# A change to a kernel

A Trainium2 kernel in Tile. Each change is traced through the code before it is run; then its result is given, and at the end why.

## The inputs

From the reference program:

~~~python
D_MODEL = 1024
BATCH = 1
SEQ = 512
DEPTH = 2
GRID_W = 64
CTX_LEN = 256
N_HEADS = 16
HEAD_DIM = D_MODEL // N_HEADS
NA_ROWS = 8
NA_COLS = 16
CONV_WIDTH = 3
FFN_HIDDEN = -(-8 * D_MODEL // (3 * 256)) * 256
EPS = 1e-6
NEG_INF = -1e30
kernel_name = "hybrid_conv_natten_prefix_dit"
_drawn_inputs = setup_inputs
def setup_inputs(seed: int = 0) -> dict:
    key = jax.random.key(seed)
    ks = jax.random.split(key, 18)
    D = D_MODEL
    n_conv = (DEPTH + 1) // 2
    n_attn = DEPTH // 2
    def nrm(k, shape):
        return jax.random.normal(k, shape, jnp.float32)
    def lin(k, shape, fan_in, gain=1.0):
        return nrm(k, shape) * (gain * fan_in ** -0.5)
    def norm_gain(k, shape):
        return 1.0 + 0.05 * nrm(k, shape)
    return {
        "x": nrm(ks[0], (BATCH, SEQ, D)),
        "c": nrm(ks[1], (BATCH, D)),
        "ctx": nrm(ks[2], (BATCH, CTX_LEN, D)),
        "c_ctx": nrm(ks[3], (D,)),
        "w_ada": lin(ks[4], (DEPTH, D, 6 * D), D, 0.5),
        "b_ada": 0.02 * nrm(ks[5], (DEPTH, 6 * D)),
        "norm_mix": norm_gain(ks[6], (DEPTH, D)),
        "norm_ffn": norm_gain(ks[7], (DEPTH, D)),
        "conv_w_in": lin(ks[8], (n_conv, D, 3 * D), D),
        "conv_w": lin(ks[9], (n_conv, CONV_WIDTH, D), CONV_WIDTH),
        "conv_w_out": lin(ks[10], (n_conv, D, D), D),
        "attn_w_qkv": lin(ks[11], (n_attn, D, 3 * D), D),
        "attn_q_norm": norm_gain(ks[12], (n_attn, HEAD_DIM)),
        "attn_k_norm": norm_gain(ks[13], (n_attn, HEAD_DIM)),
        "attn_rpb": 0.02 * nrm(ks[14], (n_attn, N_HEADS, 2 * NA_ROWS - 1, 2 * NA_COLS - 1)),
        "attn_w_out": lin(ks[15], (n_attn, D, D), D),
        "ffn_w_in": lin(ks[16], (DEPTH, D, 2 * FFN_HIDDEN), D),
        "ffn_w_out": lin(ks[17], (DEPTH, FFN_HIDDEN, D), FFN_HIDDEN),
    }
def setup_inputs(seed=0):
    import zlib
    import numpy as np
    out = dict(_drawn_inputs(seed))
    spreads = {}
    factors = {'ctx': 2.89, 'norm_ffn': 2.809, 'attn_q_norm': 8.0, 'attn_k_norm': 8.0, 'attn_rpb': 200.0}
    for name, (base, spread) in spreads.items():
        noise = np.random.default_rng([zlib.crc32(name.encode()), seed]).standard_normal(out[name].shape)
        drawn = base * np.exp(spread * noise) if base else spread * noise
        out[name] = __import__('jax').numpy.asarray(drawn.astype(out[name].dtype))
    for name, factor in factors.items():
        out[name] = (out[name] * factor).astype(out[name].dtype)
    return out
~~~

## The kernel

This version passes the check below. Parts that the changes do not touch are left out, as marked.

~~~python
from contextlib import ExitStack, nullcontext
import numpy as np
import concourse.bass as bass
import concourse.tile as tile
from concourse import mybir
from concourse._compat import with_exitstack
F32 = mybir.dt.float32
F32R = mybir.dt.float32r
AF = mybir.ActivationFunctionType
ALU = mybir.AluOpType
AX = mybir.AxisListType
P = 128
D = 1024
KT = D // P
NX = 512
NC = 256
NH = 16
HD = 64
HID = 2816
HT = HID // P
EPS = 1e-6
BIG = 1e30
V_BADA, V_NMIX, V_NFFN, V_CONV, V_C, V_CC, V_QN, V_KN = 0, 96, 112, 128, 152, 160, 168, 169
V_N = 170
C_ID, C_IND, C_SEL, C_MASK = 0, 128, 160, 288
MASK_AT = {0: (0, 192), 1: (192, 256), 2: (192, 256), 3: (448, 192)}
C_N = C_MASK + 640
# ... lines 28 to 44 left out
):
    nc = tc.nc
    const = ctx.enter_context(tc.tile_pool(name="const", bufs=1))
    xr = ctx.enter_context(tc.tile_pool(name="xr", bufs=1))
    hx = ctx.enter_context(tc.tile_pool(name="hx", bufs=1))
    wp = ctx.enter_context(tc.tile_pool(name="wp", bufs=3))
    nrm = ctx.enter_context(tc.tile_pool(name="nrm", bufs=2))
    psum = ctx.enter_context(tc.tile_pool(name="psum", bufs=1, space=bass.MemoryType.PSUM))
    rings, turn = {}, {}
    def deal(**uses):
        rings.clear()
        rings.update(uses)
    def bank(use, name):
        ring = rings[use]
        turn[use] = turn.get(use, -1) + 1
        return psum.tile([P, 512], F32, name=name, tag=f"b{ring[turn[use] % len(ring)]}")
    vt = const.tile([P, V_N], F32, name="vt")
    nc.sync.dma_start(out=vt, in_=vec)
    ct = const.tile([P, C_N], F32, name="ct")
# ... lines 64 to 66 left out
    sel = const.tile([P, P], F32R, name="sel")
    nc.vector.tensor_copy(out=sel, in_=ct[:, C_SEL:C_SEL + P])
    ones = const.tile([P, 32], F32, name="ones")
    nc.vector.memset(ones, 1.0)
    ones2 = const.tile([P, 2, 32], F32, name="ones2")
# ... lines 72 to 74 left out
    eps = const.tile([P, 1], F32, name="eps")
    nc.vector.memset(eps, EPS)
    pick = const.tile([P, 4, P], F32, name="pick")
# ... lines 78 to 80 left out
    cs = const.tile([P, KT, 32], F32, name="cs")
# ... lines 82 to 84 left out
    mod = [const.tile([P, 2, 48], F32, name=f"mod{i}") for i in range(2)]
    gains = {(0, 0): const.tile([P, 2, KT], F32, name="gain00")}
    x_t = [xr.tile([P, NX], F32, name=f"x{f}") for f in range(KT)]
    cc = [xr.tile([P, NX], F32, name=f"c{f}", tag=f"o{f}") for f in range(KT // 2)]
    c_t = [cc[f % 4][:, f // 4 * NC:(f // 4 + 1) * NC] for f in range(KT)]
    class Group:
        def __init__(self, key, tiles, cond, c0, n):
            self.key, self.cond, self.c0, self.n = key, cond, c0, n
            self.tiles = [t[:, c0:c0 + n] for t in tiles]
        def of(self, operand):
            return [[t[:, self.c0:self.c0 + self.n] for t in part] for part in operand]
    X, C = Group("x", x_t, 0, 0, NX), Group("c", c_t, 1, 0, NC)
    XA, XB = Group("x", x_t, 0, 0, NX // 2), Group("x", x_t, 0, NX // 2, NX // 2)
    FULL = {"x": X, "c": C}
    def in_order(inst):
        return tc.keep_in_program_order(inst)
    def load_set():
        return tc.keep_in_program_order(nc.scalar.add_instruction(mybir.InstLoadActFuncSet(
            name=nc.get_next_instruction_name(), engine=mybir.EngineType.Activation, act_func_set_id=6)))
    def behind(inst, prev):
        tc.add_manual_dep(inst, prev.name, mybir.DependencyInfo(
            mybir.DependencyClass.NoSync, mybir.DependencyReason.DATA), reason="order")
    def split(hi, lo, src, after=None, ordered=False):
        pinned = in_order if ordered else lambda m: m
        a = pinned(nc.scalar.copy(out=hi, in_=src))
        b = pinned(nc.vector.tensor_tensor(out=lo, in0=src, in1=hi.bitcast(F32), op=ALU.subtract))
        if after is not None:
            behind(a.ins, after[0])
            behind(b.ins, after[1])
    hold = {}
    class Stream:
        def __init__(self, items, ahead=1):
            self.items, self.ahead, self.i, self.done, self.blocks = items, ahead, 0, [], {}
            self.hold = dict(hold)
            hold.clear()
        def _emit(self):
            key, half, src, nk, wide = self.items[len(self.done)]
            if key not in self.blocks:
                raw = wp.tile([P, 2048], F32, name="raw", tag="raw")
# ... lines 124 to 128 left out
            wh = wp.tile([P, 8 * P], F32R, name="wh", tag="wh")
            wl = wp.tile([P, 8 * P], F32R, name="wl", tag="wl")
# ... lines 131 to 133 left out
            self.done.append([(wh_v[:, k, :], wl_v[:, k, :]) for k in range(nk)])
        def next(self):
            while len(self.done) < min(len(self.items), self.i + 1 + self.ahead):
                self._emit()
            w = self.done[self.i]
            self.done[self.i] = None
            self.i += 1
            return w
    def block(key, w, r0, nk, c0):
        src = w[r0:r0 + nk * P, c0:c0 + 256].rearrange("(k p) c -> p k c", p=P)
        return [(key, half, src, nk, 256) for half in range(2)]
    def single(key, w, r0, nk, c0):
        return [(key, 0, w[r0:r0 + nk * P, c0:c0 + P].rearrange("(k p) c -> p k c", p=P), nk, P)]
    def mm3_steps(outs, ws, hi, lo, step=0, first=True, last=True):
        nk = len(hi)
        for k in range(nk):
# ... lines 150 to 161 left out
    mm3_steps.begun, mm3_steps.pin, mm3_steps.pin_all = [], False, False
    def mm3(outs, ws, hi, lo, hooks=None, first=True, last=True):
        mm3_steps.begun = []
        for k in mm3_steps(outs, ws, hi, lo, 1 if hooks else 0, first, last):
            if hooks and k in hooks:
                hooks[k]()
                mm3_steps.pin = True
    class Ada:
        def __init__(self, pool):
            self.pool = pool
            self.steps = [(i, q, half) for i in range(2) for q in range(4 if i == 0 else 0, 12) for half in range(2)]
            self.pos, self.todo = 0, None
        def first_load(self, k0, n, part):
            nk = 8 // n
            raw = wp.tile([P, 2048], F32, name="raw", tag="raw")
            raw = raw.rearrange("p (k w c) -> p k w c", k=nk, w=2)
            for w in range(2):
                c0 = w * D + k0 * P
                in_order(nc.sync.dma_start(
                    out=raw[:, :, w, :], in_=w_ada[0, part * nk * P:(part + 1) * nk * P, c0:c0 + n * P].rearrange(
                        "(k p) c -> p k c", p=P)))
            return raw
        def first_sum(self, n, part, raw, between=None):
            nk, wd = 8 // n, n // 2 * P
            if part == 0:
                self.ps = bank("ada", "ada_ps")
            for j in range(4):
                for k in range(part * nk, part * nk + nk):
                    kk = k - part * nk
                    if between is not None and j == 2 and kk == 0:
                        between()
                    in_order(nc.tensor.matmul(
                        self.ps[32 * j:32 * j + 32, :wd], cs[:, k, :], raw[:, kk, j // 2, j % 2 * wd:(j % 2 + 1) * wd],
                        start=(k == 0), stop=(k == KT - 1)))
        def first_finish(self, k0, n):
            wd = n // 2 * P
            row = nrm.tile([P, 512], F32, name="row", tag="row", bufs=1)
# ... lines 199 to 204 left out
            def cols(v):
                return v.rearrange("p (w k) -> p w k", w=2)[:, :, k0:k0 + n].rearrange("p w (j s) -> p w j s", j=2)
# ... lines 207 to 212 left out
        def step(self, n=1):
            for _ in range(n):
                if self.pos < len(self.steps):
                    self._step(*self.steps[self.pos])
                    self.pos += 1
        def _step(self, i, q, half):
            raw = wp.tile([P, 2048], F32, name="raw", tag="raw")
# ... lines 220 to 223 left out
            if half == 0:
                self.flush()
                self.acc = [self.pool.tile([P, 512], F32, name=f"aa{c}", tag=f"aa{c}", bufs=1) for c in range(1 + both)]
            for kk in range(4):
                k = half * 4 + kk
                for c in range(1 + both):
# ... lines 230 to 239 left out
                    else:
                        pr = nrm.tile([P, 512], F32, name="pr", tag="t")
# ... lines 242 to 259 left out
        def finish(self, i, g):
            row = nrm.tile([P, 512], F32, name="row", tag="row", bufs=1)
# ... lines 262 to 276 left out
            gt = const.tile([P, 2, KT], F32, name=f"gain{i}{which}")
# ... lines 278 to 282 left out
    def modv(i, cond, which, f):
        return mod[i][:, cond, which * 8 + f:which * 8 + f + 1]
    def newton(v, y):
        nc.vector.tensor_tensor(out=v, in0=v, in1=y, op=ALU.mult)
        nc.vector.scalar_tensor_tensor(out=v, in0=v, scalar=-0.5, in1=y, op0=ALU.mult, op1=ALU.mult)
        return nc.vector.scalar_tensor_tensor(out=y, in0=v, scalar=1.5, in1=y, op0=ALU.add, op1=ALU.mult)
    def rsqrt(v, y):
        nc.scalar.activation(out=y, in_=v, func=AF.Ln)
        nc.scalar.activation(out=y, in_=y, func=AF.Exp, scale=-0.5)
        newton(v, y)
    def operand(key):
        n = FULL[key].n
        return [[hx.tile([P, n], F32R, name=f"h{key}{part}{f}", tag=f"h{key}{part}{f}") for f in range(KT)]
                for part in "hl"]
    class Norm:
        def __init__(self, grp, i, which, slot, apart=1):
            self.grp, self.i, self.which, self.slot, self.apart, self.parts = grp, i, which, slot, apart, []
            self.a = nrm.tile([P, grp.n], F32, name=f"acc{slot}", tag=f"acc{slot}", bufs=1)
            self.bc, self.done = None, {}
        def square(self, f, eng):
# ... lines 303 to 309 left out
            sq = nrm.tile([P, NX], F32, name="sq", tag="sq")[:, :n]
# ... lines 311 to 318 left out
        def stats(self, use="mm", ordered=True, urgent=False):
            ch = self.grp.n // 4
            v = nrm.tile([P, P], F32, name="v", tag="v", bufs=1)[:, :ch]
            self.y = nrm.tile([P, P], F32, name="y", tag="y", bufs=1)[:, :ch]
            with tc.high_priority() if urgent else nullcontext():
                st = bank(use, "st")
                for p, part in enumerate([self.a] + self.parts):
                    for j in range(4):
                        m = nc.tensor.matmul(st[32 * j:32 * j + 32, 0:ch], ones, part[:, j * ch:(j + 1) * ch],
                                             start=(p == 0), stop=(p == self.apart))
                        if ordered:
                            tc.keep_in_program_order(m)
                nc.vector.tensor_scalar(out=v, in0=st[:, 0:ch], scalar1=1.0 / D, scalar2=EPS,
                                        op0=ALU.mult, op1=ALU.add)
                nc.scalar.activation(out=self.y, in_=st[:, 0:ch], func=AF.Ln, scale=1.0 / D, bias=eps)
                e = nc.scalar.activation(out=self.y, in_=self.y, func=AF.Exp, scale=-0.5)
                self.ready = (e.ins, newton(v, self.y).ins)
        def spread(self, use="mm", ordered=True):
            ch = self.grp.n // 4
            self.bc = bank(use, "bc")
            for j in range(4):
                m = nc.tensor.matmul(self.bc[:, j * ch:(j + 1) * ch], pick[:, j, :], self.y, start=True, stop=True)
                if ordered:
                    tc.keep_in_program_order(m)
        def apply(self, out, use="mm", ordered=True, urgent=False, tiles=range(KT)):
            grp, i, which = self.grp, self.i, self.which
            n, cond = grp.n, grp.cond
            his, los = grp.of(out)
            with tc.high_priority() if urgent else nullcontext():
                if self.bc is None:
                    self.spread(use, ordered)
                bc = self.bc
                for f in tiles:
                    t = nrm.tile([P, NX], F32, name="t", tag="t")[:, :n]
                    sh = modv(i, cond, 3 * which, f)
                    nc.vector.scalar_tensor_tensor(out=t, in0=grp.tiles[f], scalar=gains[(i, which)][:, cond, f:f + 1],
                                                   in1=bc[:, :n], op0=ALU.mult, op1=ALU.mult)
                    a = nc.scalar.activation(out=his[f], in_=t, func=AF.Identity, bias=sh)
                    b = nc.vector.scalar_tensor_tensor(out=los[f], in0=t, scalar=sh, in1=his[f].bitcast(F32),
                                                       op0=ALU.add, op1=ALU.subtract)
                    self.done[f] = (a.ins, b.ins)
    def residual_tile(i, gate, f, grp, w, src, norm, hooks=None):
        hi, lo = grp.of(src)
        ps = bank("mm", "ps")[:, :grp.n]
        mm3([ps], [w], hi, lo, hooks)
        residual_add(i, gate, f, grp, ps, norm)
    def residual_add(i, gate, f, grp, ps, norm):
        nc.vector.scalar_tensor_tensor(out=grp.tiles[f], in0=ps, scalar=modv(i, grp.cond, gate, f),
                                       in1=grp.tiles[f], op0=ALU.mult, op1=ALU.add)
        if norm is not None:
            norm.square(f, nc.gpsimd)
    def residual(stream, i, gate, groups, srcs, norms=None, out=None, use="ada"):
        tail = 2 if len(groups) == 2 and norms else 0
        ws = {}
        for f in range(KT):
            ws[f] = stream.next()
            for g, grp in enumerate(groups):
                if g == 0 or f < KT - tail:
                    residual_tile(i, gate, f, grp, ws[f], srcs[g], norms and norms[g])
        if not tail:
            return
        mm3_steps.pin_all = True
        for f, hooks in ((KT - 2, {5: lambda: norms[0].stats(use, urgent=True)}), (KT - 1, {3: lambda: norms[0].spread(use)})):
            residual_tile(i, gate, f, groups[1], ws[f], srcs[1], norms[1], hooks)
        mm3_steps.pin_all = False
        norms[0].apply(out, use, urgent=True)
        hold.update({1: norms[0].ready, 2: norms[0].done[3]})
    def swiglu(tmp, ap_, i, groups, hs, chunks, ada=None, begin=None, norms=None, out=None, end=None):
        w_in, w_out = ffn_w_in[i], ffn_w_out[i]
        items, t0 = [], 0
        for ci, n_t in enumerate(chunks):
            for pr in range(n_t // 2):
                c = (t0 + 2 * pr) * P
                g = block(((ci, pr), "g"), w_in, 0, KT, c)
                u = block(((ci, pr), "u"), w_in, 0, KT, HID + c)
                items += [g[0], u[0], g[1], u[1]]
            for fp in range(KT // 2):
# ... lines 396 to 398 left out
        def gate(g, pg, pu, srcs):
            n = groups[g].n
            sg = tmp.tile([P, NX], F32, name="sg", tag="ta")[:, :n]
            nc.scalar.activation(out=sg, in_=pg[:, :n], func=AF.Silu)
            nc.vector.tensor_tensor(out=sg, in0=pu[:, :n], in1=sg, op=ALU.mult)
            ah = ap_.tile([P, n], F32R, name=f"ah{g}", tag=f"ah{g}")
            al = ap_.tile([P, n], F32R, name=f"al{g}", tag=f"al{g}")
            split(ah, al, sg)
            srcs[g][0].append(ah)
            srcs[g][1].append(al)
        for ci, n_t in enumerate(chunks):
            srcs = [([], []) for _ in groups]
            tt = 0
            if ci == 0 and begin is not None:
                ws = [st.next() for _ in range(2)]
                pss, prev = {}, {}
                def in_turn(g):
                    for m in mm3_steps.begun if g in prev else ():
                        behind(m, prev[g])
                    prev[g] = mm3_steps.last
                for g, sub, hooks, hooks3 in begin:
                    c0, c1 = sub.c0, sub.c0 + sub.n
                    if g not in pss:
                        pss[g] = [bank("mm", "ps") for _ in range(3)]
                    mm3_steps.pin_all = c0 == 0 and g == 0
                    mm3([p[:, c0:c1] for p in pss[g][:2]], ws[:2], *sub.of(hs[g]), hooks)
                    mm3_steps.pin_all = False
                    in_turn(g)
                    if c1 == groups[g].n:
                        gate(g, pss[g][0], pss[g][1], srcs)
                    if c0 == 0:
                        if len(ws) < 3:
                            ws.append(st.next())
                        grp = groups[g]
                        if grp.n == sub.n:
                            mm3([pss[g][2][:, :grp.n]], [ws[2]], *grp.of(hs[g]), hooks3)
                if begin[0][1].n < groups[0].n:
                    mm3([pss[0][2]], [ws[2]], *groups[0].of(hs[0]))
                if ada is not None:
                    ada.flush()
                wu = st.next()
                for g, grp in enumerate(groups):
                    pu = bank("mm", "ps")
                    mm3([pu[:, :grp.n]], [wu], *grp.of(hs[g]))
                    gate(g, pss[g][2], pu, srcs)
                tt = 2
                if ada is not None:
                    ada.step(2)
            while tt < n_t:
                wg, wu = st.next(), st.next()
                for g, grp in enumerate(groups):
                    pg, pu = bank("mm", "ps"), bank("mm", "ps")
                    hi, lo = grp.of(hs[g])
                    mm3([pg[:, :grp.n]], [wg], hi, lo)
                    if ada is not None and g == 0 and tt > 2:
                        ada.flush()
                    mm3([pu[:, :grp.n]], [wu], hi, lo)
# ... lines 456 to 458 left out
                tt += 1
            last = ci == len(chunks) - 1
            if last and end is not None:
                norms, out = end()
            residual(st, i, 5, groups, srcs, norms if last else None, out)
    deal(mm=list(range(6)), aux=[6], ada=[7])
    with ExitStack() as l0:
        tmp = l0.enter_context(tc.tile_pool(name="tmp0", bufs=2))
        ap0 = l0.enter_context(tc.tile_pool(name="ap0", bufs=8))
        ada = Ada(tmp)
        load_set()
        nX, nC = Norm(X, 0, 0, 0), Norm(C, 0, 0, 1)
        w_in = conv_w_in[0]
        items = []
        for pr in range(1, KT // 2):
            c, u, b = [block((pr, part), w_in, 0, KT, part * D + pr * 256) for part in (1, 2, 0)]
            items += [c[0], u[0], b[0], c[1], u[1], b[1]]
        for pr in range(KT // 2):
            items += block((("o", pr), ""), conv_w_out[0], 0, KT, pr * 256)
        st = Stream(items)
        hs = [operand("x"), operand("c")]
        groups = [X, C]
        srcs = [([], []), ([], [])]
        def conv(g, grp, f, pc, pu, pb):
            n, pad = grp.n, 8 if g == 0 else 1
            cg = tmp.tile([P, NX], F32, name="cg", tag="ta")[:, :n]
            nc.scalar.copy(out=cg, in_=pc)
            z = tmp.tile([P, NX + 16], F32, name="z", tag="tb")[:, :n + 2 * pad]
            nc.vector.tensor_tensor(out=z[:, pad:pad + n], in0=pu, in1=cg, op=ALU.mult)
            nc.gpsimd.memset(z[:, 0:1], 0.0)
            nc.gpsimd.memset(z[:, n + 2 * pad - 1:n + 2 * pad], 0.0)
            if g == 0:
                nc.gpsimd.tensor_copy(out=z[:, 1:8], in_=z[:, pad + n - 8:pad + n - 1])
                nc.gpsimd.tensor_copy(out=z[:, pad + n:pad + n + 7], in_=z[:, pad + 1:pad + 8])
            wv = [vt[:, V_CONV + j * KT + f:V_CONV + j * KT + f + 1] for j in range(3)]
            a = tmp.tile([P, NX], F32, name="a", tag="ta")[:, :n]
# ... lines 495 to 499 left out
            ah = ap0.tile([P, n], F32R, name=f"ah{g}", tag=f"ah{g}")
            al = ap0.tile([P, n], F32R, name=f"al{g}", tag=f"al{g}")
            split(ah, al, a)
            srcs[g][0].append(ah)
            srcs[g][1].append(al)
        def first_weights(q, j):
            part = (1, 2, 0)[j]
            if q < 2:
                raw = wp.tile([P, 8 * P], F32, name="fraw", tag="wh" if q == 0 else "wl")
            elif j == 2:
                raw = tmp.tile([P, 512], F32, name="fraw", tag=f"aa{q - 2}", bufs=1)
            elif q == 2:
                raw = tmp.tile([P, NX], F32, name="fraw", tag="ta")
            else:
                raw = tmp.tile([P, NX + 16], F32, name="fraw", tag="tb")
# ... lines 515 to 518 left out
            if q < 2:
                wh, wl = (ap0.tile([P, NX], F32R, name=nm, tag=nm) for nm in ("ah0", "al0"))
            else:
                if q == 2:
                    late[j] = [wp.tile([P, 8 * P], F32R, name=nm, tag=nm) for nm in ("wh", "wl")]
# ... lines 524 to 539 left out
        mm3_steps.pin_all = True
# ... lines 541 to 564 left out
            def products(j, hooks=None):
                w = [half[k0:k0 + 2] for half in ws[j]]
                mm3(pss[j], w, *[part[k0:k0 + 2] for part in hs[0]], hooks, q == 0, q == 3)
# ... lines 568 to 577 left out
        mm3_steps.pin_all = False
        nC.apply(hs[1], urgent=True)
# ... lines 580 to 588 left out
        for f in range(2, KT):
            pss = [[bank("mm", "ps")[:, :grp.n] for _ in range(3)] for grp in groups]
            for j in range(3):
                w = st.next()
                for g, grp in enumerate(groups):
                    mm3([pss[g][j]], [w], *grp.of(hs[g]))
                if j == 0:
                    ada.flush()
            for g, grp in enumerate(groups):
                conv(g, grp, f, *pss[g])
            ada.step(4 if f == 3 else 2)
        ada.flush()
        norms, hs = [Norm(X, 0, 1, 0), Norm(C, 0, 1, 1)], [operand("x"), operand("c")]
        residual(st, 0, 2, groups, srcs, norms, hs[0])
        norms1, hs1 = [], [operand("x"), operand("c")]
        def end():
            ada.flush()
            load_set()
            norms1.extend([Norm(X, 1, 0, 0), Norm(C, 1, 0, 1)])
            return norms1, hs1[0]
        nC = norms[1]
        swiglu(tmp, ap0, 0, groups, hs, (6, 8, 8), ada,
               [(0, X, {4: nC.stats}, {1: lambda: nC.apply(hs[1])}), (1, C, None, None)], end=end)
    deal(mm=[0, 1, 2], s=[3, 4], tp=[5, 6], op=[7])
    NK = NC + NX + 64
    with ExitStack() as l1:
        pa = l1.enter_context(tc.tile_pool(name="pa", bufs=2))
        po = l1.enter_context(tc.tile_pool(name="po", bufs=1))
# ... lines 617 to 619 left out
        sqc = nrm.tile([P, NX], F32, name="sqc", tag="acc0", bufs=1)
        nc.gpsimd.memset(sqc, 0.0)
        w = attn_w_qkv[0]
        items = []
        for pr in range(KT // 2):
            q, k, v = [block((pr, part), w, 0, KT, part * D + pr * 256) for part in range(3)]
            items += [q[0], k[0], v[0], q[1], k[1], v[1]]
        for pr in range(KT // 2):
            items += block((("o", pr), ""), attn_w_out[0], 0, KT - 2, pr * 256)
        st = Stream(items)
        def project(pr, r):
            wq, wk, wv = st.next(), st.next(), st.next() if pr else None
            q_sb = pa.tile([P, NX], F32, name="q_sb", tag="q_sb", bufs=1)
            k_sb = pa.tile([P, NC + NX], F32, name="k_sb", tag="k_sb", bufs=1)
            v_sb = pa.tile([P, NC + NX], F32, name="v_sb", tag="v_sb", bufs=1)
            r.update(q_sb=q_sb, k_sb=k_sb, v_sb=v_sb)
            bias = pa.tile([P, 2, 256], F32, name="bias", tag="bias", bufs=1)
            nc.scalar.dma_start(out=bias, in_=rpb[2 * pr:2 * pr + 2].rearrange("h q k -> q h k"))
            def take(ps, n, dst, gain, sq):
                if sq is None:
                    nc.scalar.copy(out=dst, in_=ps[:, :n])
                    return
                nc.scalar.activation(out=sq[:, :n], in_=ps[:, :n], func=AF.Square)
                nc.scalar.activation(out=dst, in_=ps[:, :n], func=AF.Copy, scale=gain)
            sq_q = nrm.tile([P, NX], F32, name="sq", tag="sq")
            sq_k = nrm.tile([P, NX], F32, name="sq", tag="sq")
            jobs = [(wq, NX, q_sb, g8, sq_q), (wk, NX, k_sb[:, NC:], kn, sq_k), (wv, NX, v_sb[:, NC:], None, None)]
            if pr == 0:
                pss = [bank("mm", "ps") for _ in range(3)]
                nC = norms1[1]
                mm3_steps.pin_all = True
                mm3(pss[:2], [wq, wk], *hs1[0], {4: lambda: nC.stats("tp")})
                mm3_steps.pin_all = False
                wv = st.next()
                mm3(pss[2:], [wv], *hs1[0], {1: lambda: nC.apply(hs1[1], "tp")})
                jobs[2] = (wv,) + jobs[2][1:]
                for ps, (_, n, dst, gain, sq) in zip(pss, jobs):
                    take(ps, n, dst, gain, sq)
                yield None
            else:
                for wt, n, dst, gain, sq in jobs:
                    ps = bank("mm", "ps")
                    yield from mm3_steps([ps], [wt], *hs1[0], 2)
                    take(ps, n, dst, gain, sq)
                    yield None
            for wt, n, dst, gain, sq in ((wk, NC, k_sb[:, :NC], kn, sqc), (wv, NC, v_sb[:, :NC], None, None)):
                ps = bank("mm", "ps")
                yield from mm3_steps([ps[:, :n]], [wt], *hs1[1], 4)
                take(ps, n, dst, gain, sq)
                yield None
            stt = bank("mm", "stt")
            for row, sq in ((0, sq_q), (32, sq_k), (64, sqc)):
                nc.tensor.matmul(stt[row:row + 32, :], ind, sq, start=True, stop=True)
            v = nrm.tile([P, 512], F32, name="rv", tag="row", bufs=1)[0:96]
            nc.vector.tensor_scalar(out=v, in0=stt[0:96, :], scalar1=1.0 / HD, scalar2=EPS, op0=ALU.mult, op1=ALU.add)
            r["v"] = v
            nb = pa.tile([P, 2, 640], F32, name="nb", tag="nb", bufs=1)
            for a in range(2):
                for b, lo in ((0, 64), (1, 0), (3, 0)):
                    m0, ln = MASK_AT[b]
                    nc.gpsimd.tensor_tensor(out=nb[:, a, m0:m0 + ln], in0=ct[:, C_MASK + m0:C_MASK + m0 + ln],
                                            in1=bias[:, a, lo:lo + ln], op=ALU.subtract)
            r["nb"] = nb
        def operands(r):
            q_sb, k_sb, v_sb, v = r["q_sb"], r["k_sb"], r["v_sb"], r["v"]
            y = nrm.tile([P, 512], F32, name="ry", tag="t")[0:96]
            nc.scalar.activation(out=y, in_=v, func=AF.Ln)
            nc.scalar.activation(out=y, in_=y, func=AF.Exp, scale=-0.5)
            newton(v, y)
            yh = nrm.tile([P, 512], F32R, name="yh", tag="row", bufs=1)[0:96]
            yl = nrm.tile([P, 512], F32R, name="yl", tag="t")[0:96]
            split(yh, yl, y)
            vv = pa.tile([P, 6, P], F32, name="vv", tag="vv")
            t1 = bank("mm", "t1")
            vx = v_sb[:, NC:]
            edge = nrm.tile([P, P], F32, name="edge", tag="v", bufs=1)
            nc.gpsimd.tensor_copy(out=edge[:, 0:64], in_=vx[:, 0:64])
            nc.gpsimd.tensor_copy(out=edge[:, 64:128], in_=vx[:, NX - 64:NX])
            for s in range(3):
                nc.tensor.transpose(out=t1[:, s * P:(s + 1) * P], in_=vx[:, 64 + s * P:64 + (s + 1) * P], identity=ident)
            nc.tensor.transpose(out=t1[:, 3 * P:4 * P], in_=edge, identity=ident)
            nc.scalar.copy(out=vv[:, 0:4, :].rearrange("p a b -> p (a b)"), in_=t1)
            t2 = bank("mm", "t2")
            for s in range(2):
                nc.tensor.transpose(out=t2[:, s * P:(s + 1) * P], in_=v_sb[:, s * P:(s + 1) * P], identity=ident)
            nc.vector.tensor_copy(out=vv[:, 4:6, :].rearrange("p a b -> p (a b)"), in_=t2[:, 0:2 * P])
            yield
            for row, n, dst in ((0, NX, q_sb), (32, NX, k_sb[:, NC:]), (64, NC, k_sb[:, :NC])):
                bc = bank("mm", "bc")
                nc.tensor.matmul(bc[:, :n], sel[row:row + 32, :], yh[row:row + 32, :n], start=True, stop=False)
                nc.tensor.matmul(bc[:, :n], sel[row:row + 32, :], yl[row:row + 32, :n], start=False, stop=True)
                nc.vector.tensor_tensor(out=dst, in0=dst, in1=bc[:, :n], op=ALU.mult)
            yield
            qs = [pa.tile([P, NX], F32R, name=f"qs{a}", tag=f"qs{a}") for a in range(2)]
            kh = [pa.tile([P, NK], F32R, name=f"kh{a}", tag=f"kh{a}") for a in range(2)]
            kl = pa.tile([P, NK], F32R, name="kl", tag="kl")
            nk = NC + NX
            for a in range(2):
                own, oth = slice(64 * a, 64 * a + 64), slice(64 - 64 * a, 128 - 64 * a)
                nc.scalar.copy(out=qs[a][own], in_=q_sb[own])
                nc.vector.tensor_tensor(out=qs[a][oth], in0=q_sb[own], in1=qs[a][own].bitcast(F32), op=ALU.subtract)
                nc.scalar.copy(out=kh[a][own, :nk], in_=k_sb[own])
                nc.gpsimd.tensor_copy(out=kh[a][oth, :nk], in_=k_sb[own])
                nc.vector.tensor_tensor(out=kl[own, :nk], in0=k_sb[own], in1=kh[a][own, :nk].bitcast(F32), op=ALU.subtract)
                nc.gpsimd.memset(kh[a][:, nk:].bitcast(F32), 0.0)
            nc.gpsimd.memset(kl[:, nk:].bitcast(F32), 0.0)
            r["ops"] = (qs, kh, kl, vv, r["nb"])
        def keys(t, w0):
            return bass.AP(tensor=t.tensor, offset=t.offset, ap=[t.ap[0], [w0, 2], [1, 256]])
        def scores(r, b, a):
            qs, kh, kl, vv, nb = r["ops"]
            w0 = NC + max(0, P * b - 64)
            m0, ln = MASK_AT[b]
            tot = NC + ln
            own = slice(64 * a, 64 * a + 64)
            bs = slice(b * P, (b + 1) * P)
            s = bank("s", "s")
            nc.tensor.matmul(s, qs[a][:, bs], keys(kh[a], w0), start=True, stop=False)
            nc.tensor.matmul(s, qs[a][own, bs], keys(kl[own], w0), start=False, stop=True)
            mn = pa.tile([P, 4], F32, name="mn", tag="mn", bufs=4)
            nc.vector.tensor_reduce(out=mn[:, 0:1], in_=s[:, 0:NC], op=ALU.min, axis=AX.X)
            nc.vector.tensor_tensor_reduce(out=s[:, NC:tot], in0=s[:, NC:tot], in1=nb[:, a, m0:m0 + ln],
                                           scale=1.0, scalar=mn[:, 0:1], op0=ALU.add, op1=ALU.min,
                                           accum_out=mn[:, 1:2])
            pt = pa.tile([P, 512], F32, name="pt", tag="pt")
            nc.scalar.activation(out=pt[:, :tot], in_=s[:, :tot], func=AF.Exp, scale=-1.0, bias=mn[:, 1:2],
                                 accum_out=mn[:, 2:3])
            nc.vector.reciprocal(out=mn[:, 3:4], in_=mn[:, 2:3])
            nc.vector.tensor_scalar(out=pt[:, :tot], in0=pt[:, :tot], scalar1=mn[:, 3:4], scalar2=None, op0=ALU.mult)
            return pt
        def mean(r, b, a, pt, op_):
            vv = r["ops"][3]
            own = slice(64 * a, 64 * a + 64)
            tp = bank("tp", "tp")
            tps = pa.tile([P, 512], F32, name="tps", tag="tps")
            if b == 0:
                tl = [(0, 0, P, 4), (P, 0, P, 5), (NC + 64, 0, P, 0), (NC, 0, 64, 3)]
            elif b == 3:
                tl = [(0, 0, P, 4), (P, 0, P, 5), (NC, 0, P, 2), (NC + 64, 64, P, 3)]
            else:
                tl = [(0, 0, P, 4), (P, 0, P, 5), (NC, 0, P, b - 1), (NC + P, 0, P, b)]
            for j, (c0, p0, p1, vi) in enumerate(tl):
                nc.tensor.transpose(out=tp[0:p1, j * P:(j + 1) * P], in_=pt[:, c0:c0 + p1], identity=ident)
            if b == 0:
                nc.scalar.copy(out=tps[:, 0:3 * P], in_=tp[:, 0:3 * P])
                nc.scalar.copy(out=tps[0:64, 3 * P:4 * P], in_=tp[0:64, 3 * P:4 * P])
            else:
                nc.scalar.copy(out=tps, in_=tp)
            for j, (c0, p0, p1, vi) in enumerate(tl):
                nc.tensor.matmul(op_[own, 0:P], vv[p0:p1, vi, own], tps[p0:p1, j * P:(j + 1) * P],
                                 start=(j == 0), stop=(j == 3))
        def drain(gen):
            for _ in gen:
                pass
        o_t, osrc = [], [[], []]
        def split_o(f, c0=0, c1=NX):
            if c0 == 0:
                for part, lst in zip("hl", osrc):
                    lst.append(hx.tile([P, NX], F32R, name=f"hx{part}{f}", tag=f"hx{part}{f}"))
            split(osrc[0][f][:, c0:c1], osrc[1][f][:, c0:c1], o_t[f][:, c0:c1])
        last, norms = [], []
        def load_last():
            raw = wp.tile([P, 2048], F32, name="raw", tag="raw").rearrange("p (k c) -> p k c", k=2)
            nc.sync.dma_start(out=raw, in_=attn_w_out[0, (KT - 2) * P:KT * P, :].rearrange("(k p) c -> p k c", p=P))
            for k in range(2):
                for c in range(4):
                    hi, lo = (hx.tile([P, NC], F32R, name=f"hc{part}{4 * k + c}", tag=f"hc{part}{4 * k + c}")
                              for part in "hl")
                    split(hi, lo, raw[:, k, c * 256:(c + 1) * 256], ordered=True)
                    last.append((hi, lo))
        def out_last(g, grp):
            for f in range(KT):
                w = [[t[:, f % 2 * P:(f % 2 + 1) * P] for t in last[4 * k + f // 2]] for k in range(2)]
                residual_tile(1, 2, f, grp, w, [part[KT - 2:] for part in osrc], norms[g])
                yield
        def out_first():
            for f in range(KT):
                ps = bank("mm", "ps")
                yield from mm3_steps([ps], [st.next()], osrc[0][:KT - 2], osrc[1][:KT - 2], 2)
                residual_add(1, 2, f, X, ps, None)
                yield None
        r, nxt = {}, {}
        drain(project(0, r))
        o_t += [(xr if f < 4 else po).tile([P, NX], F32, name=f"o{f}", tag=f"o{f}") for f in range(KT)]
        first, prj = operands(r), project(1, nxt)
        for g in [first, prj, first, prj, prj, first]:
            next(g, None)
        drain(prj)
        outs = out_first()
        for pr in range(KT):
            after = {}
            ops = operands(nxt) if pr + 1 < KT else iter(())
            if pr == KT - 2:
                for f in range(KT - 2):
                    split_o(f)
            if pr == KT - 1:
                split_o(KT - 2)
                load_last()
                norms += [Norm(XA, 1, 1, 0, 2), Norm(XB, 1, 1, 1, 2)]
                out_a = out_last(0, XA)
            prj = project(pr + 2, after) if pr + 2 < KT else outs
            side = [ops, prj, ops, prj, prj, ops] + [prj] * (17 if pr + 2 < KT else 9)
            if pr == KT - 1:
                side = [prj] * 12 + [out_a] * KT
            pos = 0
            cur = r
            def fill(upto):
                nonlocal pos
                while pos < min(upto, len(side)):
                    next(side[pos], None)
                    pos += 1
            units = [(b, a) for b in range(4) for a in range(2)]
            pts = {}
            op_ = None
            for u in range(len(units) + 1):
                if u < len(units):
                    pts[u] = scores(cur, *units[u])
                if u > 0:
                    b, a = units[u - 1]
                    if a == 0:
                        op_ = bank("op", "op")
                    mean(cur, b, a, pts.pop(u - 1), op_)
                    if a == 1:
                        nc.vector.tensor_copy(out=o_t[pr][:, b * P:(b + 1) * P], in_=op_[:, 0:P])
                        if pr == KT - 1 and b % 2 == 1:
                            split_o(pr, (b - 1) * P, (b + 1) * P)
                fill(2 * (u + 1) + u // 2)
            fill(len(side))
            r, nxt = nxt, after
        hs = [operand("x")]
        deal(mm=list(range(8)))
        norms[0].stats(urgent=True)
        for f, _ in enumerate(out_last(1, XB)):
            if f == 4:
                norms[0].spread()
        norms[0].apply(hs[0], urgent=True)
    with ExitStack() as l2:
        tmp = l2.enter_context(tc.tile_pool(name="tmp2", bufs=3))
        ap2 = l2.enter_context(tc.tile_pool(name="ap2", bufs=10))
        nB = norms[1]
        swiglu(tmp, ap2, 1, [X], hs, (8, 8, 6),
               begin=[(0, XA, {3: nB.stats, 6: lambda: nB.apply(hs[0])}, None), (0, XB, None, None)])
        for f in range(KT):
            nc.scalar.dma_start(out=outT[f * P:(f + 1) * P, :], in_=x_t[f])
def _const_table():
    t = np.zeros((P, C_N), np.float32)
    t[:, C_ID:C_ID + P] = np.eye(P)
    t[0:64, C_IND] = 1.0
    t[64:128, C_IND + 1] = 1.0
    for g in range(3):
        t[32 * g, C_SEL:C_SEL + 64] = 1.0
        t[32 * g + 1, C_SEL + 64:C_SEL + 128] = 1.0
    qc = np.arange(P) // 8
    for b, (m0, ln) in MASK_AT.items():
        kc = np.arange(ln) // 8 + max(0, 16 * b - 8)
        start = np.clip(qc + 16 * b - 8, 0, 48)[:, None]
        ok = (kc[None] >= start) & (kc[None] < start + 16)
        t[:, C_MASK + m0:C_MASK + m0 + ln] = np.where(ok, 0.0, BIG)
    return t
def _feat(a):
    return a.reshape(-1, P).T
def kernel(x, c, ctx, c_ctx, w_ada, b_ada, norm_mix, norm_ffn, conv_w_in, conv_w, conv_w_out,
           attn_w_qkv, attn_q_norm, attn_k_norm, attn_rpb, attn_w_out, ffn_w_in, ffn_w_out):
    import concourse.bacc as _bacc
    import concourse.tile as _tile
    from concourse.bass_utils import run_bass_kernel_spmd as _run
    f = np.asarray
    xT = f(x)[0].reshape(8, 64, D).transpose(2, 1, 0).reshape(D, NX)
    vec = np.concatenate([
        _feat(f(b_ada)), _feat(f(norm_mix)), _feat(f(norm_ffn)), _feat(f(conv_w)), _feat(f(c)), _feat(f(c_ctx)),
        np.tile(f(attn_q_norm)[0], 2)[:, None], np.tile(f(attn_k_norm)[0], 2)[:, None]], axis=1)
# ... lines 891 to 899 left out
    for name, a in ins.items():
        a = np.ascontiguousarray(a)
        arrays[f"in_{name}_dram"] = a
        args.append(nc.dram_tensor(f"in_{name}_dram", a.shape, mybir.dt.from_np(a.dtype), kind="ExternalInput").ap())
    args.append(nc.dram_tensor("out_0_dram", (D, NX), F32, kind="ExternalOutput").ap())
    with _tile.TileContext(nc, schedule_with_timeline_sim=True) as tc:
        dit_kernel(tc, *args)
    r = _run(nc, [arrays], core_ids=[0])
# ... lines 908 to 910 left out
~~~

## The check

Each version is built for the chip and then run in the instruction-level simulator with its race detector on. The run must end, and the outputs must be finite and agree with the reference within bounds. A version can fail by a data race, a semaphore race, a deadlock, NaN or inf, wrong values, a read of memory that it has not written, or a refusal by the build. The simulator fills memory that was never written with NaN and refuses most reads of bytes that still belong to an earlier tile. Tile gives a tile its slot at its first write; tiles of one tag take their slots in the order in which the code first writes them, while other ready work may be reordered; a deadlock over slots is found when the kernel is built.

## Change 1, to the kernel above

~~~diff
--- before.py
+++ after.py
@@ -420,7 +420,7 @@
                     c0, c1 = sub.c0, sub.c0 + sub.n
                     if g not in pss:
                         pss[g] = [bank("mm", "ps") for _ in range(3)]
-                    mm3_steps.pin_all = c0 == 0 and g == 0
+                    mm3_steps.pin_all = g == 0 and sub.n == NX
                     mm3([p[:, c0:c1] for p in pss[g][:2]], ws[:2], *sub.of(hs[g]), hooks)
                     mm3_steps.pin_all = False
                     in_turn(g)
@@ -673,13 +673,20 @@
             v = nrm.tile([P, 512], F32, name="rv", tag="row", bufs=1)[0:96]
             nc.vector.tensor_scalar(out=v, in0=stt[0:96, :], scalar1=1.0 / HD, scalar2=EPS, op0=ALU.mult, op1=ALU.add)
             r["v"] = v
-            nb = pa.tile([P, 2, 640], F32, name="nb", tag="nb", bufs=1)
+            if pr < KT - 1:
+                nb = pa.tile([P, 2, 640], F32, name="nb", tag="nb", bufs=1)
+                at = {(a, b): nb[:, a, MASK_AT[b][0]:sum(MASK_AT[b])] for a in range(2) for b in (0, 1, 3)}
+            else:
+                nb = [hx.tile([P, NX], F32, name=f"nb{t}", tag=f"hx{t}") for t in ("h6", "l6", "h7")]
+                at = {(a, b): nb[a][:, MASK_AT[b][0]:sum(MASK_AT[b])] for a in range(2) for b in (0, 1)}
+                at.update({(a, 3): nb[2][:, a * 192:a * 192 + 192] for a in range(2)})
             for a in range(2):
                 for b, lo in ((0, 64), (1, 0), (3, 0)):
                     m0, ln = MASK_AT[b]
-                    nc.gpsimd.tensor_tensor(out=nb[:, a, m0:m0 + ln], in0=ct[:, C_MASK + m0:C_MASK + m0 + ln],
+                    nc.gpsimd.tensor_tensor(out=at[a, b], in0=ct[:, C_MASK + m0:C_MASK + m0 + ln],
                                             in1=bias[:, a, lo:lo + ln], op=ALU.subtract)
-            r["nb"] = nb
+                at[a, 2] = at[a, 1]
+            r["nb"] = at
         def operands(r):
             q_sb, k_sb, v_sb, v = r["q_sb"], r["k_sb"], r["v_sb"], r["v"]
             y = nrm.tile([P, 512], F32, name="ry", tag="t")[0:96]
@@ -738,7 +745,7 @@
             nc.tensor.matmul(s, qs[a][own, bs], keys(kl[own], w0), start=False, stop=True)
             mn = pa.tile([P, 4], F32, name="mn", tag="mn", bufs=4)
             nc.vector.tensor_reduce(out=mn[:, 0:1], in_=s[:, 0:NC], op=ALU.min, axis=AX.X)
-            nc.vector.tensor_tensor_reduce(out=s[:, NC:tot], in0=s[:, NC:tot], in1=nb[:, a, m0:m0 + ln],
+            nc.vector.tensor_tensor_reduce(out=s[:, NC:tot], in0=s[:, NC:tot], in1=nb[a, b],
                                            scale=1.0, scalar=mn[:, 0:1], op0=ALU.add, op1=ALU.min,
                                            accum_out=mn[:, 1:2])
             pt = pa.tile([P, 512], F32, name="pt", tag="pt")
@@ -774,8 +781,12 @@
         o_t, osrc = [], [[], []]
         def split_o(f, c0=0, c1=NX):
             if c0 == 0:
-                for part, lst in zip("hl", osrc):
-                    lst.append(hx.tile([P, NX], F32R, name=f"hx{part}{f}", tag=f"hx{part}{f}"))
+                for p, lst in enumerate(osrc):
+                    if f < KT - 2:
+                        lst.append(hx.tile([P, NX], F32R, name=f"hx{'hl'[p]}{f}", tag=f"hx{'hl'[p]}{f}"))
+                    else:
+                        tag, n = (("q_sb", NX), ("k_sb", NC + NX), ("v_sb", NC + NX), ("bias", NX))[2 * (f - KT + 2) + p]
+                        lst.append(pa.tile([P, n], F32R, name=f"os{p}{f}", tag=tag, bufs=1)[:, :NX])
             split(osrc[0][f][:, c0:c1], osrc[1][f][:, c0:c1], o_t[f][:, c0:c1])
         last, norms = [], []
         def load_last():
@@ -805,54 +816,52 @@
         for g in [first, prj, first, prj, prj, first]:
             next(g, None)
         drain(prj)
-        outs = out_first()
-        for pr in range(KT):
-            after = {}
-            ops = operands(nxt) if pr + 1 < KT else iter(())
-            if pr == KT - 2:
-                for f in range(KT - 2):
-                    split_o(f)
-            if pr == KT - 1:
-                split_o(KT - 2)
-                load_last()
-                norms += [Norm(XA, 1, 1, 0, 2), Norm(XB, 1, 1, 1, 2)]
-                out_a = out_last(0, XA)
-            prj = project(pr + 2, after) if pr + 2 < KT else outs
-            side = [ops, prj, ops, prj, prj, ops] + [prj] * (17 if pr + 2 < KT else 9)
-            if pr == KT - 1:
-                side = [prj] * 12 + [out_a] * KT
-            pos = 0
-            cur = r
-            def fill(upto):
-                nonlocal pos
-                while pos < min(upto, len(side)):
+        def run(units, side, pace):
+            pts, op_, pos = {}, {}, 0
+            for u in range(len(units) + 1):
+                if u < len(units):
+                    pts[u] = scores(pairs[units[u][0]], *units[u][1:])
+                if u > 0:
+                    pr, b, a = units[u - 1]
+                    if a == 0:
+                        op_ = bank("op", "op")
+                    mean(pairs[pr], b, a, pts.pop(u - 1), op_)
+                    if a == 1:
+                        nc.vector.tensor_copy(out=o_t[pr][:, b * P:(b + 1) * P], in_=op_[:, 0:P])
+                        if pr >= KT - 2 and b % 2 == 1:
+                            split_o(pr, (b - 1) * P, (b + 1) * P)
+                while pos < min(pace(u), len(side)):
                     next(side[pos], None)
                     pos += 1
-            units = [(b, a) for b in range(4) for a in range(2)]
-            pts = {}
-            op_ = None
-            for u in range(len(units) + 1):
-                if u < len(units):
-                    pts[u] = scores(cur, *units[u])
-                if u > 0:
-                    b, a = units[u - 1]
-                    if a == 0:
-                        op_ = bank("op", "op")
-                    mean(cur, b, a, pts.pop(u - 1), op_)
-                    if a == 1:
-                        nc.vector.tensor_copy(out=o_t[pr][:, b * P:(b + 1) * P], in_=op_[:, 0:P])
-                        if pr == KT - 1 and b % 2 == 1:
-                            split_o(pr, (b - 1) * P, (b + 1) * P)
-                fill(2 * (u + 1) + u // 2)
-            fill(len(side))
-            r, nxt = nxt, after
-        hs = [operand("x")]
+            for g in side[pos:]:
+                next(g, None)
+        pairs = {0: r, 1: nxt}
+        for pr in range(KT - 2):
+            pairs[pr + 2] = {}
+            ops, prj = operands(pairs[pr + 1]), project(pr + 2, pairs[pr + 2])
+            run([(pr, b, a) for b in range(4) for a in range(2)], [ops, prj, ops, prj, prj, ops] + [prj] * 17,
+                lambda u: 2 * (u + 1) + u // 2)
+            del pairs[pr]
+        for f in range(KT - 2):
+            split_o(f)
+        load_last()
+        norms += [Norm(XA, 1, 1, 0, 2), Norm(XB, 1, 1, 1, 2)]
+        hs = []
+        def after_a():
+            yield from out_last(0, XA)
+            norms[0].stats()
+            yield
+            norms[0].spread()
+            yield
+            hs.append(operand("x"))
+            for f in range(KT):
+                norms[0].apply(hs[0], tiles=[f])
+                yield
+        ops, outs, nxt = operands(pairs[KT - 1]), out_first(), after_a()
+        run([(pr, 2 * h + b, a) for h in range(2) for pr in (KT - 2, KT - 1) for b in range(2) for a in range(2)],
+            [ops, outs, ops, outs, outs, ops] + [outs] * 21 + [nxt] * 19, lambda u: 5 * (u + 1) // 2)
         deal(mm=list(range(8)))
-        norms[0].stats(urgent=True)
-        for f, _ in enumerate(out_last(1, XB)):
-            if f == 4:
-                norms[0].spread()
-        norms[0].apply(hs[0], urgent=True)
+        drain(out_last(1, XB))
     with ExitStack() as l2:
         tmp = l2.enter_context(tc.tile_pool(name="tmp2", bufs=3))
         ap2 = l2.enter_context(tc.tile_pool(name="ap2", bufs=10))
~~~

### Trace

**Step 1. Hunks.**
- `swiglu`: `pin_all` becomes `g == 0 and sub.n == NX`. This touches PE order only, for the XA half of the last FFN.
- `project`: the bias table `nb` of pair 7 moves to three [128, 512] tiles under `hx` tags `hxh6`, `hxl6`, `hxh7`. `r["nb"]` becomes a dict of views.
- `scores`: `in1=nb[a, b]`.
- `split_o`: for f = 6 and 7 the tiles move to `pa` tags `q_sb`, `k_sb`, `v_sb`, `bias`.
- Main loop: `run`, pairs 6 and 7 interleaved by halves, `load_last` and both `Norm`s earlier, `after_a` inside the run, `out_last(1, XB)` alone at the end.

**Step 2. Views of `nb`.** For pairs 0 to 6 the dict holds columns 0:192, 192:448 and 448:640, as `m0:m0 + ln` gave. For pair 7, b=0 and b=1 fill 0:448 of `nb[a]`, and b=3 takes `nb[2][:, a*192:a*192+192]`, which ends at 384 of 512. `at[a, 2] = at[a, 1]` matches `MASK_AT[2] == MASK_AT[1]`. All six views are written by GpSimd from SBUF operands. `scores` reads them as the SBUF input beside one PSUM input, within the Trainium skill's limit of one PSUM tensor input on VectorE. Widths equal `ln`.

**Step 3. Who holds `hxh6`, `hxl6`, `hxh7` before pair 7's table?** `operand` names its tags `h{key}{part}{f}`, so these are tiles of `hs1[0]`. Their last readers are the three X jobs of `project(7)`, traced before the `nb` lines of the same generator. The wait is on earlier work only.

**Step 4. Would one `nb` slot have blocked the interleave?** `nb(6)` is written in run 4 and must wait for pair 5's scores in run 5. `bias(7)` waits for `nb(6)`'s reads of `bias(6)`. Then `nb(7)` needs only `bias(7)` and the `hx` slots, so it does not wait on pair 6's scores, which finish only at u = 11. No cycle.

**Step 5. Generator counts.** Runs 0 to 5 give `project` 20 nexts (3 + 17) and `operands` 3, as before; operands has two yields, so the third next sets `r["ops"]`. The last run gives `outs` 3 + 21 = 24 nexts, the same as the old 12 + 12. `after_a` yields 8 + 1 + 1 + 8 = 18 times, so 19 nexts finish it. The side list is 6 + 21 + 19 = 46 long; `pace(16)` is 42, and `for g in side[pos:]` runs the last four.

**Step 6. The last run by hand.** Pace gives 2, 5, 7, 10, 12 for u = 0 to 4. Operands of pair 7 sit at positions 0, 2 and 5, done by the end of u = 2. Units 0 to 3 are pair 6, b 0 and 1; units 4 to 7 are pair 7. `scores(pairs[7])` first appears at u = 4, after `r["ops"]` exists. The `pa` operand tags have two slots, and only pairs 6 and 7 are live: pair 5's run has ended.

**Step 7. Are the borrowed tags free for `split_o`?** `split_o(6, 0, 256)` comes at u = 4 and takes `q_sb` and `k_sb`. Pair 7's last reads of them are the `qs`, `kh`, `kl` lines in operands' third part, at u = 2. `split_o(7, 0, 256)` comes at u = 8 and takes `v_sb`, last read by the transposes and `edge` copies at u = 0, and `bias`, last read by `nb(7)`. Widths are 512 or 768 F32, the old sizes, so space does not grow. `[:, :NX]` keeps the row within the tile.

**Step 8. Does `out_last(0, XA)` read an unwritten half?** `nxt` starts at position 27; `pace(10) = 27`, so its first next is in u = 11. It reads `osrc[6]` and `osrc[7]` columns 0:256, written at u = 4 and u = 8. The second halves come at u = 12 and u = 16; `out_last(1, XB)` is traced after the run. `out_first` reads only the first six, split before the run.

**Step 9. `load_last` early.** It writes `hch*` and `hcl*`, the tiles of `hs1[1]`, last read in the C jobs of `project(7)`. Its `raw` takes one of three slots: with one-item lookahead, at most block o0 remains half used, so a slot frees from older blocks. Its pinned copies follow work none of which waits on later code. `_emit`'s unseen lines are not needed. `acc0` was `sqc`, last read in `project(7)`; the new `Norm` accumulator is written only from u = 11 on.

**Step 10. `operand("x")` over the bias table.** Apply for f = 0 is position 37, so f = 6 is 43 and f = 7 is 44, both in the tail after u = 16. The last `scores` of pair 7 is at u = 15. `hxh0` to `hxh5` wait for `out_first`, finished at position 26. All orders go forward.

**Step 11. PSUM in the run.** Stats, spread and `out_last` draw from mm banks 0, 1, 2. After `spread` no further mm bank is drawn until apply is traced through f = 7, across eight separate applies. `s`, `tp` and `op` keep their rings, and `op_` is drawn per pair and block with both heads consecutive.

**Step 12. XA unpinned in the last FFN.** Could XB's `first_mm`, which the Trainium skill says clears the whole bank's bits over its quadrants, cut into an unfinished XA sum? XA and XB share each bank by columns. `behind(m, prev[g])` puts XB's opening matmuls after `mm3_steps.last`, the final XA matmul. That line directly protects the second output. The first output's tail is earlier in program order, which Tile keeps for matmuls into one bank of one tile. XB also needs `nB.apply`, whose spread is ordered behind hook 6. `mm3_steps` is partly left out, so its pins after hooks cannot be read. The first FFN keeps `pin_all` for X, since `sub.n` is 512 there.

**Step 13. Names.** `pairs` is filled before `run` is called; `nxt` is rebound only after its dict is stored; `hs` is filled by position 37 and read after the run.

**Step 14. Forecast.** No read before write, cyclic slot wait or illegal operand was found. The riskiest new access is `operand("x")` and `split_o` reusing slots of live pair-7 data; the first is closed by position 43 falling after u = 15, the second by operands finishing at u = 2. What remains is the unpinned XA chain, held by `in_turn`. The version is expected to pass.

Verdict before the run: it passes the check (chance of passing: 80 in 100).

### Result

The version passed the check.

## Why change 1 passed

A near version deadlocked:

~~~text
DeadlockException: Deadlock detected!
Tile nb_10377 (needed by I-10378, InstTensorTensor from kernel.py::680) is waiting for a slot of tag 'nb' (without tag= or offset=, a tile's tag is its name) of pool 'pa' (bufs=1); all of that tag's slots are held by nb_9978.
Tile s_10725 (needed by I-10726, InstMatmult from kernel.py::737) is waiting for a slot of tag 'b3' of pool 'psum' (bufs=1); all of that tag's slots are held by s_10637.
Tile s_10765 (needed by I-10766, InstMatmult from kernel.py::737) is waiting for a slot of tag 'b4' of pool 'psum' (bufs=1); all of that tag's slots are held by s_10676.
[cut]
~~~

From that version to this one:

~~~diff
--- before.py
+++ after.py
@@ -674,11 +674,18 @@
             nc.vector.tensor_scalar(out=v, in0=stt[0:96, :], scalar1=1.0 / HD, scalar2=EPS, op0=ALU.mult, op1=ALU.add)
             r["v"] = v
-            nb = pa.tile([P, 2, 640], F32, name="nb", tag="nb", bufs=1)
+            if pr < KT - 1:
+                nb = pa.tile([P, 2, 640], F32, name="nb", tag="nb", bufs=1)
+                at = {(a, b): nb[:, a, MASK_AT[b][0]:sum(MASK_AT[b])] for a in range(2) for b in (0, 1, 3)}
+            else:
+                nb = [hx.tile([P, NX], F32, name=f"nb{t}", tag=f"hx{t}") for t in ("h6", "l6", "h7")]
+                at = {(a, b): nb[a][:, MASK_AT[b][0]:sum(MASK_AT[b])] for a in range(2) for b in (0, 1)}
+                at.update({(a, 3): nb[2][:, a * 192:a * 192 + 192] for a in range(2)})
             for a in range(2):
                 for b, lo in ((0, 64), (1, 0), (3, 0)):
                     m0, ln = MASK_AT[b]
-                    nc.gpsimd.tensor_tensor(out=nb[:, a, m0:m0 + ln], in0=ct[:, C_MASK + m0:C_MASK + m0 + ln],
+                    nc.gpsimd.tensor_tensor(out=at[a, b], in0=ct[:, C_MASK + m0:C_MASK + m0 + ln],
                                             in1=bias[:, a, lo:lo + ln], op=ALU.subtract)
-            r["nb"] = nb
+                at[a, 2] = at[a, 1]
+            r["nb"] = at
         def operands(r):
             q_sb, k_sb, v_sb, v = r["q_sb"], r["k_sb"], r["v_sb"], r["v"]
@@ -739,5 +746,5 @@
             mn = pa.tile([P, 4], F32, name="mn", tag="mn", bufs=4)
             nc.vector.tensor_reduce(out=mn[:, 0:1], in_=s[:, 0:NC], op=ALU.min, axis=AX.X)
-            nc.vector.tensor_tensor_reduce(out=s[:, NC:tot], in0=s[:, NC:tot], in1=nb[:, a, m0:m0 + ln],
+            nc.vector.tensor_tensor_reduce(out=s[:, NC:tot], in0=s[:, NC:tot], in1=nb[a, b],
                                            scale=1.0, scalar=mn[:, 0:1], op0=ALU.add, op1=ALU.min,
                                            accum_out=mn[:, 1:2])
~~~

The danger is pair 7's bias table. `project(7)` writes it before the last run, and that run orders its units pair 6 first half, pair 7 first half, pair 6 second half, pair 7 second half. Pair 6's table is therefore read until u = 11, while pair 7's is read from u = 4.

In the near version both tables use tag `nb` of pool `pa` with `bufs=1`. The message shows `nb_10377` waiting on `nb_9978`, likely pair 7 on pair 6. Pair 7's scores can fill their `s` banks, but their `tensor_tensor_reduce` needs the missing table, so b3 and b4 stay held: `s_10725` and `s_10765` wait on `s_10637` and `s_10676`. Pair 6's second-half scores come later in the same two-bank ring, so they cannot run and release the first table. That closes the cycle. The slot and ordering rules come from the checker's statement, the stuck tags from the message.

In this version `tag=f"hx{t}"` puts pair 7's table in `hxh6`, `hxl6`, `hxh7`. Their old `hs1[0]` tiles are last read by project(7)'s X jobs, traced earlier. The next owners, apply's f = 6 and 7, come at side positions 43 and 44, after the last scores at u = 15. In the earlier kernel one slot sufficed because each pair's scores finished before the next pair's began.

The trace in hindsight. The forecast was right. Step 4 decided it: the new table "does not wait on pair 6's scores, which finish only at u = 11"; the near version's deadlock shows the other case. Step 10 closed the other end of the borrowed slots.

Step 9's free `raw` slot rests on left-out `_emit` lines, so its remark that those lines "are not needed" is unsupported. Step 10's "`out_first`, finished at position 26" rests on left-out yields of `mm3_steps`. Step 12 rests on the unseen contents of `mm3_steps.begun` and `mm3_steps.last`, and on program order for the first output. The pass settles the build and the simulated results for all three; a chip was not run.

To carry over. When work on two items is interleaved where it used to run one after the other, check every single-slot tile whose readers now overlap: a second tile that waits for the first item's last reader deadlocks if that reader is queued behind the second item in another ring and the second item holds all of that ring's slots until it gets the tile.
